# A change to a kernel

A Trainium2 kernel in raw Bass. Each change is traced through the code before it is run; then its result is given, and at the end why.

## The inputs

From the reference program:

~~~python
D_MODEL = 1024
BATCH = 1
SEQ = 256
DEPTH = 1
HEAD_DIM = 64
MOBA_HEADS = 8
NSA_HEADS = 8
NSA_GROUPS = 2
NSA_HPG = NSA_HEADS // NSA_GROUPS
N_HEADS_TOTAL = MOBA_HEADS + NSA_HEADS
MOBA_WIDTH = MOBA_HEADS * HEAD_DIM
NSA_WIDTH = NSA_HEADS * HEAD_DIM
NSA_KV_WIDTH = NSA_GROUPS * HEAD_DIM
MOBA_BLOCK = 256
MOBA_TOPK = 3
CMP_LEN = 32
CMP_STRIDE = 16
CMP_HIDDEN = 256
SEL_BLOCK = 64
SEL_TOPN = 16
WINDOW = 512
NUM_BUCKETS = 32
MAX_DISTANCE = 1024
Q_CHUNK = 64
EPS = 1e-6
NEG = -1e30
BIG = 1e30
SPLIT_SIZES = (MOBA_WIDTH, MOBA_WIDTH, MOBA_WIDTH, MOBA_WIDTH, NSA_WIDTH, NSA_KV_WIDTH, NSA_KV_WIDTH, NSA_KV_WIDTH, NSA_KV_WIDTH, NSA_KV_WIDTH, NSA_KV_WIDTH, 3 * NSA_HEADS, NSA_WIDTH, 2 * D_MODEL)
IN_WIDTH = sum(SPLIT_SIZES)
DEPTH_2 = 2
GRID_W = 64
CTX_LEN = 256
N_Q_HEADS = 8
N_KV_HEADS = 2
ATTN_WIDTH = N_Q_HEADS * HEAD_DIM
KV_WIDTH = 2 * N_KV_HEADS * HEAD_DIM
CONV_CH = D_MODEL - ATTN_WIDTH
CONF_K = 31
ROPE_AXIS_DIM = HEAD_DIM // 2
Q_BLOCK = 128
def setup_inputs(seed=0):
    out = dict(first_inputs(seed))
    for name, value in second_inputs(seed + 1).items():
        if name != "x":
            out[name + "_2"] = value
    for name, value in third_inputs(seed + 2).items():
        if name != "x":
            out[name + "_3"] = value
    return out
def setup_inputs(seed=0):
    import zlib
    import numpy as np
    out = dict(_drawn_inputs(seed))
    spreads = {}
    factors = {'q_norm_a': 2.928,
     'k_norm_a': 3.3,
     'q_norm_b': 4.051,
     'k_norm_cmp': 5.12,
     'k_norm_sel': 4.935,
     'k_norm_win': 4.574,
     'cmp_pos_k': 5.923,
     'cmp_pos_v': 2.68,
     'ev_q_g_2': 8.0,
     'ev_k_g_2': 8.0,
     'ev_ln_b_2': 4.265,
     'mem_norm_3': 8.0,
     'gla_gate_b_3': 3.329,
     'gla_out_norm_3': 13.427,
     'mem_qk_norm_3': 8.0,
     'conv_b_3': 2.91}
    for name, (base, spread) in spreads.items():
        noise = np.random.default_rng([zlib.crc32(name.encode()), seed]).standard_normal(out[name].shape)
        drawn = base * np.exp(spread * noise) if base else spread * noise
        out[name] = jnp.asarray(drawn.astype(out[name].dtype))
    for name, factor in factors.items():
        out[name] = (out[name] * factor).astype(out[name].dtype)
    return out
~~~

## The kernel

This version passes the check below. Parts that the changes do not touch are left out, as marked.

~~~python
from contextlib import ExitStack
import math
import numpy as np
import concourse.bass as bass
from concourse import mybir
F32 = mybir.dt.float32
ALU = mybir.AluOpType
ACT = mybir.ActivationFunctionType
AX = mybir.AxisListType
D = 1024
S = 256
P = 128
# ... lines 13 to 20 left out
FF_TILES = FF3 // P
# ... lines 22 to 108 left out
class Steps:
# ... lines 110 to 117 left out
    def after(self, name):
        return self.sem, self.planned[name] if self.planned is not None else 1
    def latest(self):
        return self.sem, self.n
def rows_of(w, k0, k1, c0, c1):
    return w[k0 * P:k1 * P, c0:c1].rearrange("(k p) n -> p k n", p=P)
def weight_chunks(A):
    chunks = {}
    def chunk(name, kt, n, *pieces):
        chunks[name] = (len(chunks), kt, n, pieces)
    def whole(name, w, k0, k1, c0, c1):
        chunk(name, k1 - k0, c1 - c0, (0, rows_of(w, k0, k1, c0, c1)))
# ... lines 130 to 158 left out
    for i in range(2):
        chunk(f"ev_glu{i}", 8, 512, (0, rows_of(ev, 0, 8, 768 + 256 * i, 1024 + 256 * i)),
# ... lines 161 to 163 left out
    for i in range(2):
        whole(f"ev_out{i}", A["ev_w_out_2"][0], 0, 8, 512 * i, 512 * i + 512)
    moe(0)
    sc = A["sc_w_in_2"][0]
    for i in range(8):
        chunk(f"sc{i}", 8, 384, *[(P * j, rows_of(sc, 0, 8, 1024 * j + P * i, 1024 * j + P * i + P)) for j in range(3)])
# ... lines 170 to 172 left out
    for l, (name, w, width) in enumerate((("diff", "w_in_diff_3", 2560), ("gla", "w_in_gla_3", 2576))):
# ... lines 174 to 180 left out
        for i in range(FF_TILES // 2):
            chunk(f"up{l}_{i}", 8, 512, (0, rows_of(up, 0, 8, 256 * i, 256 * i + 256)),
# ... lines 183 to 188 left out
def program(nc, A, out, planned):
# ... lines 190 to 199 left out
    with ctx:
# ... lines 201 to 211 left out
        arena = sb("arena", [P, ARENA])
# ... lines 213 to 244 left out
        pe_s, act_s, dve_s, pool_s, sp_s = (Steps(sem(f"{e}_steps"), planned.get(e)) for e in ("pe", "act", "dve", "pool", "sp"))
# ... lines 246 to 252 left out
        def slot(name):
            n, kt, width, _ = chunks[name]
            return ring[:, n % RING, 0:kt * width].rearrange("p (k n) -> p k n", n=width)
# ... lines 256 to 278 left out
            v.wait_ge(*pool_s.after(f"{tag}.rstd"))
            v.tensor_scalar(xn[:, 1, :], x[:, 1, :], stats[:, 5:6], None, ALU.mult).then_inc(*dve_s.signals(f"{tag}.xn1"))
        def normed(tag):
            return [(act_s, f"{tag}.xn0"), (dve_s, f"{tag}.xn1")]
        def norm_in_place_dve(tag, buf):
            v = nc.vector
            for t in range(2):
                v.wait_ge(*dve_s.latest())
                v.tensor_tensor_reduce(out=s_buf[:, :, :].rearrange("p a b -> p (a b)"), in0=buf[:, t, :], in1=buf[:, t, :], scale=1.0,
                                       scalar=0.0, op0=ALU.mult, op1=ALU.add, accum_out=stats[:, 112 + t:113 + t])\
                    .then_inc(*dve_s.signals(*([f"{tag}.ss"] if t else [])))
            v.wait_ge(*pool_s.after(f"{tag}.rstd"))
            for t in range(2):
                v.tensor_scalar(buf[:, t, :], buf[:, t, :], stats[:, 116 + t:117 + t], None, ALU.mult)\
                    .then_inc(*dve_s.signals(f"{tag}.xn{t}"))
        def head_norm_dve(*args, **how):
            for _ in head_norm_parts(*args, **how):
                pass
        def head_norm_parts(tag, buf, n_heads, gain, width=HD, scale=None, before=(), scratch_to=None, p=P, tiles=2):
            v = nc.vector
            waits(v, *before)
            sq = (scratch_to if scratch_to is not None else xn)
            n = n_heads * width
            sq = sq[0:p, 0:tiles, 0:n].rearrange("p t (h d) -> p t h d", d=width)
            q = buf.rearrange("p t (h d) -> p t h d", d=width)
            ss = [stats[0:p, 16 + 24 * i:16 + 24 * i + tiles * n_heads].rearrange("p (t h) -> p t h", h=n_heads) for i in range(3)]
            v.tensor_tensor(sq, q, q, ALU.mult).then_inc(*dve_s.signals())
            yield
            v.wait_ge(*dve_s.latest())
            v.tensor_reduce(ss[0], sq, AX.X, ALU.add).then_inc(*dve_s.signals(f"{tag}.ss"))
            yield
            v.wait_ge(*pool_s.after(f"{tag}.rstd"))
            v.tensor_tensor(q, q, ss[2].unsqueeze(3).to_broadcast([p, tiles, n_heads, width]), ALU.mult)\
                .then_inc(*dve_s.signals())
            for t in range(tiles):
                yield
                v.wait_ge(*dve_s.latest())
                g = gain.unsqueeze(1).to_broadcast([p, n_heads, width])
                if scale is None:
                    v.tensor_tensor(q[:, t], q[:, t], g, ALU.mult).then_inc(*dve_s.signals(*([tag] if t == tiles - 1 else [])))
                else:
                    v.scalar_tensor_tensor(out=q[:, t], in0=q[:, t], scalar=scale, in1=g, op0=ALU.mult, op1=ALU.mult)\
                        .then_inc(*dve_s.signals(*([tag] if t == tiles - 1 else [])))
        def rstd_pool(tag, a, b, c, width, by=dve_s, tile=""):
            g = nc.gpsimd
            g.wait_ge(*by.after(f"{tag}.ss{tile}"))
            g.tensor_scalar(b, a, 1.0 / width, EPS, ALU.mult, ALU.add).then_inc(*pool_s.signals())
            g.wait_ge(*pool_s.latest())
            half = constant("minus_half", b.shape[0]).to_broadcast(list(b.shape))
            g.tensor_tensor(c, b, half, ALU.pow).then_inc(*pool_s.signals(f"{tag}.rstd{tile}"))
        def norm_pool(tag):
            rstd_pool(tag, stats[:, 0:1], stats[:, 2:3], stats[:, 4:5], D, by=act_s, tile="0")
            rstd_pool(tag, stats[:, 1:2], stats[:, 3:4], stats[:, 5:6], D)
        def norm_in_place_pool(tag):
            rstd_pool(tag, stats[:, 112:114], stats[:, 114:116], stats[:, 116:118], D)
        def head_norm_pool(tag, n_heads, width=HD, p=P, tiles=2):
            rstd_pool(tag, *[stats[0:p, 16 + 24 * i:16 + 24 * i + tiles * n_heads] for i in range(3)], width)
        def turn_normed_pe(tag, items, norm):
            for t in range(2):
                waits(nc.tensor, normed(norm)[t])
                for i, (src, _, _, _) in enumerate(items):
                    p, b = i // 2, turn_bank(tag, i // 2)
                    if t == 0 and i % 2 == 0:
                        claim(b)
                    at = 256 * (i % 2) + P * t
                    ins = nc.tensor.transpose(bank[b][:, at:at + P], src(t), ident)
# ... lines 345 to 351 stand in the diff
            waits(nc.tensor, *before)
            for i, (src, dst, _, _) in enumerate(items):
                p, b = i // 2, turn_bank(tag, i // 2)
                if i % 2 == 0:
                    claim(b)
                for t in range(tiles):
                    n = dst.shape[0]
                    at = 256 * (i % 2) + P * t
                    ins = nc.tensor.transpose(bank[b][0:n, at:at + tokens], src(t), constant("ident", tokens)[:, 0:tokens])
                if i % 2 or i == len(items) - 1:
                    ins.then_inc(*pe_s.signals(f"{tag}.T{p}"))
                    lend(b, ((act_s, dve_s)[p % 2], f"{tag}.e{p}"))
        def turn_evac(tag, items, parity, before=(), tokens=P, tiles=2):
            eng, steps = ((nc.scalar, act_s), (nc.vector, dve_s))[parity]
            waits(eng, *before)
            for i, (_, dst, scale, shift) in enumerate(items):
                p, b = i // 2, turn_bank(tag, i // 2)
                if p % 2 != parity:
                    continue
                if i % 2 == 0:
                    eng.wait_ge(*pe_s.after(f"{tag}.T{p}"))
                at, n = 256 * (i % 2), dst.shape[0]
                src = bank[b][0:n, at:at + P * (tiles - 1) + tokens]
                if parity == 0:
                    if scale is None:
                        ins = nc.scalar.activation(dst, src, ACT.Copy)
                    elif shift is None:
                        ins = nc.scalar.activation(dst, src, ACT.Copy, scale=scale)
                    else:
                        ins = nc.scalar.activation(dst, src, ACT.Identity, bias=shift, scale=scale)
                elif scale is None:
                    ins = nc.vector.tensor_copy(dst, src)
                elif shift is None:
                    ins = nc.vector.tensor_scalar(dst, src, scale, None, ALU.mult)
                else:
                    ins = nc.vector.tensor_scalar(dst, src, scale, shift, ALU.mult, ALU.add)
                last = i % 2 or i == len(items) - 1
                ins.then_inc(*steps.signals(*([f"{tag}.e{p}"] if last else [])))
        def turned(tag, items):
            n = (len(items) + 1) // 2
            return [((act_s, dve_s)[p % 2], f"{tag}.e{p}") for p in range(max(0, n - 2), n)]
        def feature_items(src, dst, n, scale=None, shift=None):
            return [(lambda t, k=k: src[:, t, P * k:P * k + P], dst[:, k, :], scale(k) if scale else None,
                     shift(k) if shift else None) for k in range(n)]
        def pair_items(src, dst, n, scale=None):
            return feature_items(src, dst, n, (lambda k: scale) if scale is not None else None)
        def twice_dve(tag, src, dst, heads, before=()):
            waits(nc.vector, *before)
            for t in range(src.shape[1]):
                n = src.shape[0]
                for r in range(2):
                    nc.vector.tensor_copy(dst[:, t, 0:heads * P].rearrange("p (h r d) -> p h r d", r=2, d=HD)[:, :, r],
                                          src[:, t].rearrange("p (h d) -> p h d", d=HD))\
# ... lines 405 to 411 stand in the diff
            waits(t_, *before)
            w = slot(chunk)
            n = n or w.shape[2]
            kt = w.shape[1]
            for t in range(2):
# ... lines 417 to 423 stand in the diff
                lend(b, (by[t], f"{name}.free{t}"))
        def dense_T_pe(name, rhs, blocks, by=(dve_s, dve_s), before=()):
            t_ = nc.tensor
            await_chunk(t_, name)
            waits(t_, *before)
            w = slot(name)
            for t in range(2):
                b = acc_banks(name) + t
                claim(b)
                for j in range(2 * t, min(2 * t + 2, blocks)):
                    for k in range(8):
                        ins = t_.matmul(bank[b][:, 256 * (j % 2):256 * (j % 2) + 256], w[:, k, P * j:P * j + P], rhs[:, k, :],
                                        start=(k == 0), stop=(k == 7), skip_group_check=True)
                ins.then_inc(*pe_s.signals(f"{name}.acc{t}", *([f"used {name}"] if t else [])))
                lend(b, (by[t], f"{name}.free{t}"))
        def copy_acc(name, dst, tiles, before=()):
            for t in tiles:
                eng, steps = ((nc.scalar, act_s), (nc.vector, dve_s))[t]
                waits(eng, *before)
                eng.wait_ge(*pe_s.after(f"{name}.acc{t}"))
                d = dst(t)
                src = bank[acc_banks(name) + t][:, 0:d.shape[-1]]
                ins = nc.scalar.activation(d, src, ACT.Copy) if t == 0 else nc.vector.tensor_copy(d, src)
                ins.then_inc(*steps.signals(f"{name}.free{t}"))
        def score_bank(i):
            return bank[(4, 5, 2)[i % 3]]
        def biased(i, n):
            return s_buf[:, :, :].rearrange("p a (b c) -> p (a b) c", c=S)[:, i % 3, 0:n]
        def exponentials(i, n):
            if n <= S:
                return p_buf[:, :, :].rearrange("p a (b c) -> p (a b) c", c=S)[:, i % 3, 0:n]
            return (p_buf[:, 0, 0:n], p_buf[:, 1, 0:n], s_buf[:, 1, 0:n])[i % 3]
        def attention_pe(tag, units, before=(), also=None):
            t_ = nc.tensor
            waits(t_, *before)
            claim(0, 1, 2, 3, 4, 5, 6, 7)
            for i in range(len(units) + 3):
                if i < len(units):
                    u = units[i]
                    if i >= 3:
                        steps, name = (dve_s, f"{tag}.s{i - 3}") if units[i - 3]["bias"] is not None else (act_s, f"{tag}.p{i - 3}")
                        t_.wait_ge(*steps.after(name))
                    t_.matmul(score_bank(i)[:, 0:u["keys"]], u["q"], u["k"], start=True, stop=True)\
                        .then_inc(*pe_s.signals(f"{tag}.qk{i}"))
                if 2 <= i < len(units) + 2:
                    j, u = i - 2, units[i - 2]
                    if u["valid"] is not None:
                        t_.wait_ge(*dve_s.after(f"{tag}.v{j}"))
                    else:
                        t_.wait_ge(*act_s.after(f"{tag}.p{j}"))
                    if j >= 2:
                        t_.wait_ge(*act_s.after(f"{tag}.pt{j - 2}"))
                    p = exponentials(j, u["keys"])
                    for k in range(-(-u["keys"] // P)):
                        n = min(P, u["keys"] - P * k)
                        ins = t_.transpose(bank[6 + j % 2][0:n, P * k:P * k + P], p[:, P * k:P * k + n], ident)
                    ins.then_inc(*pe_s.signals(f"{tag}.T{j}"))
                if i >= 3:
                    j, u = i - 3, units[i - 3]
                    t_.wait_ge(*act_s.after(f"{tag}.pt{j}"))
                    if j >= 2:
                        t_.wait_ge(*dve_s.after(f"{tag}.o{j - 2}"))
                    for k, v in enumerate(u["v"]):
                        n = min(P, u["keys"] - P * k)
                        ins = t_.matmul(bank[j % 2][:, 0:v.shape[-1]], pT_buf[0:n, j % 2, P * k:P * k + P], v,
                                        start=(k == 0), stop=(k == len(u["v"]) - 1))
# ... lines 490 to 498 left out
        def attention_act(tag, units, before=(), also=None):
            a = nc.scalar
            waits(a, *before)
            for i in range(len(units) + 3):
                if 2 <= i < len(units) + 2:
# ... lines 504 to 507 left out
                    kt = -(-u["keys"] // P)
                    n = min(P, u["keys"])
                    a.activation(pT_buf[0:n, j % 2, 0:kt * P], bank[6 + j % 2][0:n, 0:kt * P], ACT.Copy)\
                        .then_inc(*act_s.signals(f"{tag}.pt{j}"))
                if i < len(units):
# ... lines 513 to 517 left out
                    src = biased(i, n) if u["bias"] is not None else score_bank(i)[:, 0:n]
# ... lines 519 to 522 left out
        def attention_dve(tag, units, before=(), also=None):
# ... lines 524 to 527 left out
            for i in range(len(units) + 3):
                if i >= 3 and units[i - 3]["factor"] is not None:
                    v.wait_ge(*dve_s.after(f"{tag}.r{i - 3}"))
                    v.tensor_tensor(weight(i - 3), one_over(i - 3), units[i - 3]["factor"], ALU.mult).then_inc(*dve_s.signals(f"{tag}.f{i - 3}"))
                if i < len(units):
# ... lines 533 to 535 left out
                    if u["bias"] is not None:
# ... lines 537 to 544 left out
                if 1 <= i <= len(units) and units[i - 1]["valid"] is not None:
# ... lines 546 to 553 left out
                if i >= 3:
                    j, u = i - 3, units[i - 3]
                    f = one_over(j) if u["factor"] is None else weight(j)
                    v.wait_ge(*dve_s.after(f"{tag}.r{j}" if u["factor"] is None else f"{tag}.f{j}"))
# ... lines 558 to 570 left out
        def pair(xT, h, t=None):
            v = xT[HD * (h % 2):HD * (h % 2) + HD, h // 2, :]
            return v if t is None else v[:, P * t:P * t + P]
        def residual_dve(name, half, gate=None):
            v = nc.vector
            for t in range(2):
# ... lines 577 to 579 left out
                if gate is not None:
# ... lines 581 to 590 left out
        for l, name in enumerate(("diff", "gla")):
# ... lines 592 to 698 left out
        load_n.update(x=16, const=16, cols=16, rows=16, side=16 * 5, bias=32)
        def block1_act():
# ... lines 701 to 711 left out
            turn_evac("h1", h1_items, 0)
# ... lines 713 to 745 left out
            for z in (ZA, ZB):
                v = p1[:, :, z:z + 512]
                a.activation(v, v, ACT.Silu).then_inc(*act_s.signals(f"silu{z}"))
# ... lines 749 to 760 left out
            turn_evac("hctx", hctx_items, 0)
            turn_evac("m", m_items, 0)
        def block1_dve():
# ... lines 764 to 769 left out
            turn_evac("h1", h1_items, 1)
            def head_norm(name, c0, heads, piece):
                v.wait_ge(*dve_s.latest())
                v.wait_ge(*act_s.after(f"in{piece}.free0"))
                head_norm_dve(name, p1[:, :, c0:c0 + HD * heads], heads, row(0, name), scratch_to=s_buf)
# ... lines 775 to 825 left out
            v.wait_ge(*act_s.after(f"silu{ZB}"))
# ... lines 827 to 855 left out
            turn_evac("hctx", hctx_items, 1)
# ... lines 857 to 867 left out
        def block1_pe():
            t_ = nc.tensor
            loaded(t_, "const")
            turn_normed_pe("h1", h1_items, "n1")
            def project(i, before=()):
                dense_pe(f"in{i}", lambda k: hT[:, k, :], before=before)
            project(5, before=turned("h1", h1_items))
# ... lines 875 to 917 left out
            for dst, at, i in ((bank[7][0:64, 0:64], (0, 64), 0), (bank[7][0:15, 64:128], (0, 15), 1), (bank[7][0:15, 128:192], (32, 47), 1)):
                for j in range(2):
                    c0 = 64 * (2 * i + j)
                    ins = t_.matmul(dst, pT_buf[:, 0, c0 + at[0]:c0 + at[1]], w2[:, i, j, :], start=(j == 0), stop=(j == 1), skip_group_check=True)
# ... lines 922 to 933 left out
            turn_pe("qb", qb_items, before=[(dve_s, "twice w")])
            turn_pe("qa", qa_items, before=[(dve_s, "k_norm_a")])
            project(7)
            attention_pe("b1", units1, before=turned("qa", qa_items) + turned("qb", qb_items) + [(dve_s, "cmp.kTc")],
                         also=ada_pe)
            for i in range(4):
                if i == 1:
                    turn_pe("y", y_items, before=[(dve_s, f"y{QB}")])
                dense_pe(f"gm{i}", lambda k: hT[:, k, :], by=(act_s, act_s))
# ... lines 943 to 946 left out
            for w in range(2):
                for i in range(2):
                    dense_pe(f"branch_{'ab'[w]}{i}", lambda k, w=w: yT[:, 4 * w + k, :], chunk=f"branch_{'ab'[w]}", by=(dve_s, dve_s),
                             before=turned("y", y_items), c0=512 * i, n=512, last=(i == 1))
            turn_pe("hctx", hctx_items, before=[(dve_s, "nctx.xn1")])
            turn_pe("m", m_items, before=[(dve_s, "merged11")])
            for i in range(2):
                dense_pe(f"out1_{i}", lambda k: hT[:, k, :], by=(dve_s, dve_s), before=turned("m", m_items))
# ... lines 955 to 968 left out
        catT = view(12920, 8, S)
# ... lines 970 to 972 left out
        def scale_col(l, i, k):
            return scales[:, 24 * l + 8 * i + k:24 * l + 8 * i + k + 1]
        def gate_banks(l):
            other = 2 - acc_banks(("ev_own", "sc0")[l])
            return 4, 5, other, other + 1
        def gates_pe(l):
            waits(nc.tensor, (dve_s, "scales"))
            for i, at in enumerate(gate_banks(l)):
                claim(at)
                for b in range(4):
                    k = 4 * (i % 2) + b
                    ins = nc.tensor.matmul(bank[at][:, P * b:P * b + P], mod[:, l, (2, 5)[i // 2], k, 0:1].to_broadcast([P, P]), ident,
                                           start=True, stop=True, skip_group_check=True)
                ins.then_inc(*pe_s.signals(f"gate{l}{i}"))
                lend(at, (act_s, f"gate{l}{i}"))
        def gates_act(l):
            waits(nc.scalar, (dve_s, ("out1_1.x1", "moe0.x3")[l]))
            for i, at in enumerate(gate_banks(l)):
                nc.scalar.wait_ge(*pe_s.after(f"gate{l}{i}"))
                nc.scalar.activation(gates[:, i // 2, 512 * (i % 2):512 * (i % 2) + 512], bank[at][:, :], ACT.Copy)\
                    .then_inc(*act_s.signals(f"gate{l}{i}"))
        hx_items = feature_items(xn, hT, 8, scale=lambda k: scale_col(0, 0, k), shift=lambda k: shift_col(0, 0, k))
        hctx_items = feature_items(ctx_raw, ctxT, 8, scale=lambda k: scale_col(0, 1, k), shift=lambda k: shift_col(0, 0, k, 1))
        h2_items = [feature_items(xn, hT, 8, scale=lambda k, l=l: scale_col(l, 2, k), shift=lambda k, l=l: shift_col(l, 3, k)) for l in range(2)]
        twice_ctx, twice_own = p_buf[:, :, 0:256], p_buf[:, :, 256:512]
        kx_items = pair_items(twice_ctx, kxT[:, :, 0:S], 2) + pair_items(twice_own, kxT[:, :, S:2 * S], 2)
        qx_items = pair_items(qx, qxT, 4, -ATT_SCALE)
        o_items = feature_items(qx, catT, 4)
        units2 = []
        for h in range(8):
            g, lo = h // 4, HD * (h % 2)
            for t in range(2):
                units2.append(unit(pair(qxT, h, t), kxT[lo:lo + HD, g, :], [kv[:, k, P + HD * g:P + HD * g + HD] for k in range(4)],
                                   512, qx[:, t, HD * h:HD * h + HD]))
        def even_pe():
            t_ = nc.tensor
            own, other = (lambda k: hT[:, k, :]), (lambda k: ctxT[:, k, :])
            dense_pe("ev_ctx", other, chunk="ev_kv", before=turned("hctx", hctx_items), last=False)
            gates_pe(0)
            turn_pe("hx", hx_items, before=normed("n2"))
            dense_pe("ev_own", own, chunk="ev_kv", before=turned("hx", hx_items))
            dense_T_pe("ev_glu0", hT, 4, by=(dve_s, act_s))
            dense_pe("ev_q", own)
            dense_T_pe("ev_glu1", hT, 4, by=(dve_s, act_s))
            turn_pe("qx", qx_items, before=[(dve_s, "rope q")])
            turn_pe("kx", kx_items, before=[(dve_s, "twice own")])
            def layer_norm_sums(step):
                if step == LN_AT:
                    waits(t_, (pool_s, "conv0"), (dve_s, "conv3"))
                    for k in range(4):
                        ins = t_.matmul(bank[3][:, 0:S], ones128, cv[:, k, :], start=(k == 0), stop=(k == 3))
                    ins.then_inc(*pe_s.signals("ln0"))
                elif step == LN_AT + 3:
                    waits(t_, (act_s, "cv sq"))
                    for t in range(2):
                        for k in range(4):
                            ins = t_.matmul(bank[3][:, t:t + 1], cv_sq[:, k, P * t:P * t + P], constant("one"), start=(k == 0), stop=(k == 3),
                                            skip_group_check=True)
                    ins.then_inc(*pe_s.signals("ln1"))
                elif step == LN_AT + 6:
                    waits(t_, (pool_s, "ln.rstd"))
                    for t in range(2):
                        ins = t_.matmul(bank[3][:, P * t:P * t + P], stats[:, 64 + t:65 + t].to_broadcast([P, P]), ident, start=True, stop=True,
                                        skip_group_check=True)
                    ins.then_inc(*pe_s.signals("ln2"))
            attention_pe("b2", units2, before=turned("kx", kx_items) + turned("qx", qx_items), also=layer_norm_sums)
# ... lines 1039 to 1045 stand in the diff
            copy_acc("ev_ctx", lambda t: kv[:, t, :], [0], before=[(dve_s, "out1_1.x1")])
            turn_evac("hx", hx_items, 0, before=[(dve_s, "scales")])
            gates_act(0)
            copy_acc("ev_own", lambda t: kv[:, 2 + t, :], [0])
            for i in range(2):
                a.wait_ge(*pe_s.after(f"ev_glu{i}.acc1"))
                a.activation(pT_buf[:, i, :], bank[acc_banks(f"ev_glu{i}") + 1][:, :], ACT.Sigmoid).then_inc(*act_s.signals(f"ev_glu{i}.free1"))
                if i == 0:
                    copy_acc("ev_q", lambda t: qx[:, t, :], [0])
            turn_evac("qx", qx_items, 0)
            turn_evac("kx", kx_items, 0)
            def squares(step):
                if step == LN_AT + 2:
                    a.wait_ge(*dve_s.after("cv centred"))
                    a.activation(cv_sq, cv, ACT.Square).then_inc(*act_s.signals("cv sq"))
            attention_act("b2", units2, before=[(dve_s, "glu1")], also=squares)
            turn_evac("o2", o_items, 0)
            a.wait_ge(*dve_s.after("ln y"))
            for k in range(4):
                a.activation(catT[:, 4 + k, :], cv[:, k, :], ACT.Silu, bias=col("ev_ln_b_2", k), scale=col("ev_ln_g_2", k))\
                    .then_inc(*act_s.signals(*(["ln silu"] if k == 3 else [])))
        LN_AT = 11
        def conv31(taps, tiles):
            v = nc.vector
            for tap in taps:
                for k in tiles:
                    w = col("ev_conv_w_2", 4 * tap + k)
                    src = glu[:, k, tap:tap + S]
                    if tap == taps[0]:
                        v.wait_ge(*dve_s.latest())
                    else:
                        v.wait_ge(dve_s.sem, dve_s.n - (len(tiles) - 1))
                    if tap:
                        ins = v.scalar_tensor_tensor(out=cv[:, k, :], in0=src, scalar=w, in1=cv[:, k, :], op0=ALU.mult, op1=ALU.add)
                    else:
                        ins = v.tensor_scalar(cv[:, k, :], src, w, col("ev_conv_b_2", k), ALU.mult, ALU.add)
                    ins.then_inc(*dve_s.signals(*([f"conv{k}"] if tap == CONF_K - 1 else [])))
        def rope_dve(tag, buf, heads, tmp):
            v = nc.vector
            q = buf.rearrange("p t (h d) -> p t h d", d=HD)
            x1, x2 = q[:, :, :, 0:32], q[:, :, :, 32:64]
            n = 2 * heads * 32
            t1, t2 = (tmp[:, i, 0:n].rearrange("p (t h d) -> p t h d", h=heads, d=32) for i in range(2))
            trig = [constant(c).rearrange("p (t d) -> p t d", d=32).unsqueeze(2).to_broadcast([P, 2, heads, 32]) for c in ("cos", "sin")]
            v.wait_ge(*dve_s.latest())
            for o, a, b in ((t1, x1, trig[1]), (t2, x2, trig[1]), (x1, x1, trig[0]), (x2, x2, trig[0])):
                for t in range(2):
                    v.tensor_tensor(o[:, t], a[:, t], b[:, t], ALU.mult).then_inc(*dve_s.signals())
                v.wait_ge(*dve_s.latest())
            v.tensor_tensor(x1, x1, t2, ALU.subtract).then_inc(*dve_s.signals())
            v.tensor_tensor(x2, x2, t1, ALU.add).then_inc(*dve_s.signals(tag))
            v.wait_ge(*dve_s.latest())
        def even_dve():
            v = nc.vector
            norm_dve("n2")
            v.memset(glu, 0.0).then_inc(*dve_s.signals())
            copy_acc("ev_ctx", lambda t: kv[:, t, :], [1])
            turn_evac("hx", hx_items, 1)
            copy_acc("ev_own", lambda t: kv[:, 2 + t, :], [1])
            v.wait_ge(*dve_s.latest())
            loaded2(v, "rows1")
            v.wait_ge(*pe_s.after("hx.T3"))
            head_norm_dve("ev_k_g", kv[:, :, 0:P], 2, row(1, "ev_k_g_2"), scratch_to=s_buf4, tiles=4, before=[(act_s, "ev_own.free0")])
            rope_dve("rope k", kv[:, 2:4, 0:P], 2, s_buf)
            twice_dve("twice ctx", kv[:, 0:2, 0:P], twice_ctx, 2)
            twice_dve("twice own", kv[:, 2:4, 0:P], twice_own, 2)
# ... lines 1112 to 1125 left out
            def conv_and_norm(step):
# ... lines 1127 to 1134 left out
                elif step == LN_AT + 4:
                    v.wait_ge(*pe_s.after("ln1"))
                    v.tensor_copy(stats[:, 16:18], bank[3][:, 0:2]).then_inc(*dve_s.signals("ln.ss"))
                elif step == LN_AT + 6:
                    v.wait_ge(*pe_s.after("ln2"))
                    v.tensor_tensor(cv, cv, bank[3][:, 0:S].unsqueeze(1).to_broadcast([P, 4, S]), ALU.mult).then_inc(*dve_s.signals("ln y"))
            attention_dve("b2", units2, also=conv_and_norm)
            turn_evac("o2", o_items, 1)
# ... lines 1143 to 1151 left out
        def even_pool():
# ... lines 1153 to 1160 left out
            head_norm_pool("ln", 1, width=512)
# ... lines 1162 to 1195 left out
        def moe_pool(l):
            waits(nc.gpsimd, ((act_s, "ln silu"), (dve_s, "moe0.x3"))[l])
# ... lines 1198 to 1290 left out
        def moe_pe(l):
# ... lines 1292 to 1294 left out
            waits(t_, *turned(f"h{tag}", h2_items[l]))
# ... lines 1296 to 1381 left out
        def short_pe():
            gates_pe(1)
            turn_pe("hs", hs_items, before=normed("ns"))
            for i in range(8):
                dense_T_pe(f"sc{i}", hT, 3, before=turned("hs", hs_items) if i == 0 else ())
            for i in range(2):
                dense_pe(f"sc_out{i}", lambda k: scT[:, k, :], by=(dve_s, dve_s), before=[(dve_s, "sc6.free0")], late=[(dve_s, "sc7.free0")])
# ... lines 1389 to 1431 left out
        MQ = (2304, 2320)
# ... lines 1433 to 1446 left out
        mix_items = [feature_items(p3[l][:, :, 0:768], hT, 6) + feature_items(p3[l][:, :, MQ[l]:MQ[l] + 256], hT[:, 6:8], 2) for l in range(2)]
# ... lines 1448 to 1478 left out
        def gla_z_pe():
            t_ = nc.tensor
            waits(t_, *turned("gl", gl_items))
# ... lines 1482 to 1515 left out
        def gla_pe():
            t_ = nc.tensor
            claim(0, 1, 2, 3, 4, 5)
            waits(t_, *turned("past", past_items), *turned("future", future_items))
# ... lines 1520 to 1541 left out
            for b in range(4):
                lend(b, (dve_s, "gla o7"))
# ... lines 1544 to 1599 left out
        def gla_dve():
# ... lines 1601 to 1625 left out
            head_norm_dve("gla norm", p[:, :, 0:768], NH3, row(2, "gla_out_norm_3"), width=DV)
            v.wait_ge(*dve_s.latest())
            v.wait_ge(*act_s.after("silu r"))
# ... lines 1629 to 1632 left out
        def down_bank(l, half, t):
            last = acc_banks(f"up{l}_{FF_TILES // 2 - 1}")
            return (2 - last if half == 0 else last) + t
        def ffn_pe(l):
# ... lines 1637 to 1639 left out
            for i in range(FF_TILES // 2):
                dense_T_pe(f"up{l}_{i}", hT, 4, by=(act_s, act_s), before=turned(tag, hf_items[l]) if i == 0 else ())
                if (l, i) == (0, MEMKV1_AFTER - 1):
                    turn_pe("hm1", hm_items[1], before=[(dve_s, "nm1.xn1")])
                if (l, i) == (0, MEMKV1_AFTER):
                    dense_pe("memkv1", lambda k: hmT[1][:, k, :], before=turned("hm1", hm_items[1]))
# ... lines 1646 to 1666 left out
        def ffn_act(l):
# ... lines 1668 to 1672 left out
            for i in range(n + 1):
# ... lines 1674 to 1685 left out
                if (l, i) == (0, MEMKV1_AFTER - 1):
                    turn_evac("hm1", hm_items[1], 0)
                if (l, i) == (0, MEMKV1_AFTER):
                    copy_acc("memkv1", lambda t: mkv[1][:, t, :], [0])
        def ffn_dve(l):
# ... lines 1691 to 1697 left out
            for i in range(n + 1):
# ... lines 1699 to 1719 left out
                if (l, i) == (0, MEMKV1_AFTER - 1):
                    turn_evac("hm1", hm_items[1], 1)
                if (l, i) == (0, MEMKV1_AFTER):
                    copy_acc("memkv1", lambda t: mkv[1][:, t, :], [1])
                    v.wait_ge(*dve_s.latest())
                    head_norm_dve("mem k1", mkv[1][:, :, 0:256], 4, row(2, "mem_qk_norm_3", 128 + 64, 64), before=[(act_s, "memkv1.free0"), (pe_s, "hf0.T3")])
# ... lines 1726 to 1730 left out
        name3 = (("diff", 5), ("gla", 6))
        def third_pool():
# ... lines 1733 to 1742 left out
            head_norm_pool("diff q", 12)
            head_norm_pool("diff k", 12)
            head_norm_pool("diff norm", 6, width=P)
            g.wait_ge(*dve_s.after("diff norm"))
# ... lines 1747 to 1752 left out
            head_norm_pool("gla norm", NH3, width=DV)
# ... lines 1754 to 1756 left out
        def third_act():
            a = nc.scalar
            norm_act("na0", [(dve_s, "final.x0")])
            turn_evac("ha0", ha_items[0], 0)
            piece3(0, 4, 0)
            turn_evac("hm0", hm_items[0], 0)
# ... lines 1763 to 1771 left out
            attention_act("diff", diff_units)
            attention_act("mem0", mem_units[0])
            turn_evac("mix0", mix_items[0], 0)
            ffn_act(0)
            norm_act("na1", [(dve_s, "down0.x10")])
            turn_evac("ha1", ha_items[1], 0)
# ... lines 1778 to 1788 left out
            a.activation(r, r, ACT.Silu).then_inc(*act_s.signals("silu r"))
# ... lines 1790 to 1793 left out
            turn_evac("mix1", mix_items[1], 0)
            ffn_act(1)
        def third_dve():
            v = nc.vector
            norm_dve("na0")
            turn_evac("ha0", ha_items[0], 1)
# ... lines 1800 to 1802 left out
            turn_evac("hm0", hm_items[0], 1)
# ... lines 1804 to 1807 left out
            v.wait_ge(*pe_s.after("hm0.T3"))
            head_norm("mem q0", p3[0][:, :, MQ[0]:MQ[0] + 256], 4, row(2, "mem_qk_norm_3", 0, 64), "diff4.free0")
            piece3(0, 0, 1)
            copy_acc("memkv0", lambda t: mkv[0][:, t, :], [1])
            head_norm("mem k0", mkv[0][:, :, 0:256], 4, row(2, "mem_qk_norm_3", 64, 64), "memkv0.free0")
            piece3(0, 1, 1)
            head_norm("diff q", p3[0][:, :, 0:768], 12, row(2, "diff_qk_norm_3", 0, 64), "diff1.free0")
            for i in range(2):
                lv = [row(2, "diff_lambda_3", 64 * (2 * i + j), 64) for j in range(2)]
                v.tensor_tensor_reduce(out=s_buf[:, i, 0:64], in0=lv[0], in1=lv[1], scale=1.0, scalar=0.0, op0=ALU.mult, op1=ALU.add,
                                       accum_out=stats[:, 120 + i:121 + i]).then_inc(*dve_s.signals(*(["lam sums"] if i else [])))
            piece3(0, 2, 1)
            head_norm("diff k", p3[0][:, :, 768:1536], 12, row(2, "diff_qk_norm_3", 64, 64), "diff2.free0")
            turn_evac("mq0", mem_items[0], 1)
            loaded2(v, "bias3")
            v.memset(table3[0:64, :, 128:192], MASKED).then_inc(*dve_s.signals())
            piece3(0, 3, 1)
            v.wait_ge(*act_s.after("lam exps"))
            v.scalar_tensor_tensor(out=minus_lam, in0=stats[:, 123:124], scalar=-0.2, in1=stats[:, 122:123], op0=ALU.add, op1=ALU.subtract)\
                .then_inc(*dve_s.signals())
            turn_evac("dq", diff_items, 1)
            v.wait_ge(*dve_s.latest())
            v.wait_ge(*act_s.after("diff3.free0"))
            attention_dve("diff", diff_units)
            v.wait_ge(*dve_s.latest())
            diff_norm = head_norm_parts("diff norm", p3[0][:, :, 0:768], 6, row(2, "diff_out_norm_3"), width=P, scale=0.8)
            attention_dve("mem0", mem_units[0], also=lambda step: next(diff_norm, None))
            v.wait_ge(*dve_s.latest())
            turn_evac("mix0", mix_items[0], 1)
            residual_dve("out3_0_0", 0)
            residual_dve("out3_0_1", 1)
            ffn_dve(0)
            norm_dve("na1")
            turn_evac("ha1", ha_items[1], 1)
            piece3(1, 4, 1)
            piece3(1, 5, 1)
            turn_evac("gl", gl_items, 1)
            head_norm("mem q1", p3[1][:, :, MQ[1]:MQ[1] + 256], 4, row(2, "mem_qk_norm_3", 128, 64), "gla5.free0")
            piece3(1, 0, 1)
            turn_evac("mq1", mem_items[1], 1)
            gla_gate_dve()
            piece3(1, 1, 1)
            gla_decay_dve()
            piece3(1, 3, 1)
            turn_evac("past", past_items, 1)
            piece3(1, 2, 1)
            turn_evac("future", future_items, 1)
            gla_states_dve()
            attention_dve("mem1", mem_units[1])
            gla_dve()
            turn_evac("mix1", mix_items[1], 1)
            residual_dve("out3_1_0", 0)
            residual_dve("out3_1_1", 1)
            ffn_dve(1)
        def third_pe():
            def project(l, i, before=()):
                dense_pe(f"{name3[l][0]}{i}", lambda k: hT[:, k, :], before=before)
            def out3(l):
                for i in range(2):
                    dense_pe(f"out3_{l}_{i}", lambda k: hT[:, k, :], by=(dve_s, dve_s), before=turned(f"mix{l}", mix_items[l]))
            turn_normed_pe("ha0", ha_items[0], "na0")
            project(0, 4, turned("ha0", ha_items[0]))
            turn_pe("hm0", hm_items[0], before=[(dve_s, "nm0.xn1")])
            project(0, 0)
            dense_pe("memkv0", lambda k: hmT[0][:, k, :], before=turned("hm0", hm_items[0]))
            project(0, 1)
            project(0, 2)
            turn_pe("mq0", mem_items[0], before=[(dve_s, "mem k0")])
            project(0, 3)
            turn_pe("dq", diff_items, before=[(dve_s, "diff k")])
            attention_pe("diff", diff_units, before=turned("dq", diff_items) + [(act_s, "diff3.free0")])
            attention_pe("mem0", mem_units[0], before=turned("mq0", mem_items[0]))
            turn_pe("mix0", mix_items[0], before=[(dve_s, "diff norm")])
            out3(0)
            ffn_pe(0)
            turn_normed_pe("ha1", ha_items[1], "na1")
            project(1, 4, turned("ha1", ha_items[1]))
            project(1, 5)
            turn_pe("gl", gl_items, before=[(act_s, "gla4.free0"), (dve_s, "gla4.free1")])
            project(1, 0)
            turn_pe("mq1", mem_items[1], before=[(dve_s, "mem q1")])
            gla_z_pe()
            project(1, 1)
            gla_sums_pe()
            project(1, 3)
            turn_pe("past", past_items, before=[(dve_s, "kie")])
            project(1, 2)
            turn_pe("future", future_items, before=[(dve_s, "ke")])
            gla_states_pe()
            attention_pe("mem1", mem_units[1], before=turned("mq1", mem_items[1]))
            gla_pe()
            turn_pe("mix1", mix_items[1], before=[(dve_s, "mixed1")])
            out3(1)
            ffn_pe(1)
        def load_plain(sp, name):
            n, kt, width, pieces = chunks[name]
            for c0, src in pieces:
                sp.dma_start(slot(name)[:, :, c0:c0 + src.shape[2]], src).then_inc(landed[n % RING], 16)
        def moe_parts(l):
            return [f"moe{l}_{e}{w}" for e in range(N_EXPERTS) for w in ("g0", "g1", "u0", "u1", "d0", "d1")]
        def load_moe(sp, l):
            parts = moe_parts(l)
            first = chunks[parts[0]][0]
            for c in range(RING):
                sp.wait_ge(*pe_s.after(f"used {names[first + c - RING]}"))
                load_plain(sp, parts[c])
            def part(c, i, expert):
                w = A[("moe_w_gate_2", "moe_w_up_2", "moe_w_down_2")[(c % 6) // 2]][l]
                s = (first + c) % RING
                sp.wait_ge(moe_used, 12 * i + (96 * l + c + 1))
                src = w[bass.ds(expert, 1), 512 * (c % 2):512 * (c % 2) + 512, :].rearrange("e (k p) n -> p (e k) n", p=P)
                sp.dma_start(ring[:, s, :].rearrange("p (k n) -> p k n", n=D), src).then_inc(landed[s], 16)
            with sp.Fori(0, N_EXPERTS // 2 - 1) as i:
                for c in range(12):
                    part(c, i, 2 * i + (1 + c // 6))
            for c in range(6):
                part(c, N_EXPERTS // 2 - 1, N_EXPERTS - 1)
        @block.sync
        def _(sp):
            skip = set(moe_parts(0) + moe_parts(1))
            sp.dma_start(x[:, :, :], A["x"][0].rearrange("(t p) d -> p t d", p=P)).then_inc(s_load["x"], 16)
            sp.dma_start(const[:, :], A["const"]).then_inc(s_load["const"], 16)
            sp.dma_start(cols[:, :], A["cols"]).then_inc(s_load["cols"], 16)
            for name in names:
                n = chunks[name][0]
                if name in skip:
                    if name.endswith("_0g0"):
                        load_moe(sp, int(name[3]))
                    continue
                if n >= RING:
                    before = names[n - RING]
                    if before in skip:
                        sp.wait_ge(moe_used, 96 * int(before[3]) + 96 - RING + n - chunks[f"moe{before[3]}_15d1"][0])
                    else:
                        sp.wait_ge(*pe_s.after(f"used {before}"))
                load_plain(sp, name)
            sp.wait_ge(*dve_s.after('down1.x11'))
            sp.dma_start(out[0].rearrange("(t p) d -> p t d", p=P), x[:, :, :]).then_inc(s_load["x"], 16)
            sp.wait_ge(s_load["x"], 32)
        @block.gpsimd
        def _(pool):
# ... lines 1949 to 2001 left out
~~~

## The check

Each version is built for the chip and then run in the instruction-level simulator with its race detector on. The run must end, and the outputs must be finite and agree with the reference within bounds. A version can fail by a data race, a semaphore race, a deadlock, NaN or inf, wrong values, a read of memory that it has not written, or a refusal by the build. The simulator fills memory that was never written with NaN and refuses most reads of bytes that still belong to an earlier tile. The race detector takes semaphore waits and drains, with what follows from them, as order. Queue order serves between TensorE's matmuls and transposes, except in the row-tile case below; on another engine it does not order a compute instruction's write after an earlier compute instruction's read, whatever the distance. It also counts as data races, when nothing orders them, two engines on one PSUM bank and 32-partition quadrant, reads included; two matmuls from different row tiles of one tiling mode into one bank and quadrant; and two Pool instructions in which different Q7 cores both read or both write the same 16 partitions, the cores being counted from each operand's start partition. A wait on an engine's compute instruction covers its earlier compute instructions. Most reads of SBUF or PSUM bytes last written under another tensor's name are refused, padding included.

## Change 1, to the kernel above

~~~diff
--- before.py
+++ after.py
@@ -345,7 +345,7 @@
                     if t and i % 2:
                         ins.then_inc(*pe_s.signals(f"{tag}.T{p}"))
                         lend(b, ((act_s, dve_s)[p % 2], f"{tag}.e{p}"))
-        IN_FOUR_BANKS = ("h1", "hmoe0", "hmoe1", "ha0", "ha1", "hf0", "hf1")
+        IN_FOUR_BANKS = ("h1", "hmoe0", "hmoe1", "ha0", "ha1", "hf0", "hf1", "hctx", "hm0", "hm1", "y", "m", "mix0", "mix1")
         def turn_bank(tag, pair_no):
             return 4 + pair_no if tag in IN_FOUR_BANKS else 6 + pair_no % 2
         def turn_pe(tag, items, before=(), tokens=P, tiles=2):
@@ -405,7 +405,7 @@
                         .then_inc(*dve_s.signals(*([tag] if r and t == src.shape[1] - 1 else [])))
         def acc_banks(name):
             return 2 * (acc_order.index(name) % 2)
-        def dense_pe(name, lhsT, chunk=None, by=(act_s, dve_s), before=(), c0=0, n=None, last=True, late=()):
+        def dense_pe(name, lhsT, chunk=None, by=(act_s, dve_s), before=(), c0=0, n=None, last=True, late=(), late_k=None):
             t_ = nc.tensor
             chunk = chunk or name
             await_chunk(t_, chunk)
@@ -417,7 +417,7 @@
                 b = acc_banks(name) + t
                 claim(b)
                 for k in range(kt):
-                    if k == kt - 1:
+                    if k == (kt - 1 if late_k is None else late_k):
                         waits(t_, *late)
                     ins = t_.matmul(bank[b][:, 0:n], lhsT(k)[:, P * t:P * t + P], w[:, k, c0:c0 + n], start=(k == 0), stop=(k == kt - 1))
                 ins.then_inc(*pe_s.signals(f"{name}.acc{t}", *([f"used {chunk}"] if t and last else [])))
@@ -1039,7 +1039,7 @@
             lend(3, (dve_s, "ln y"))
             turn_pe("o2", o_items, before=[(dve_s, "b2.o15")])
             for i in range(2):
-                dense_pe(f"ev_out{i}", lambda k: catT[:, k, :], by=(dve_s, dve_s), before=turned("o2", o_items) + [(act_s, "ln silu")])
+                dense_pe(f"ev_out{i}", lambda k: catT[:, k, :], by=(dve_s, dve_s), before=turned("o2", o_items), late=[(act_s, "ln silu")], late_k=4)
         def even_act():
             a = nc.scalar
             norm_act("n2", [(dve_s, "out1_1.x0")])
~~~

### Trace

1. Hunks in order.
   - Hunk 1 adds `hctx`, `hm0`, `hm1`, `y`, `m`, `mix0`, `mix1` to `IN_FOUR_BANKS`. Their transposes move from banks 6/7 alternating to banks 4..7, for both PE and the evacuation.
   - Hunk 2 adds `late_k=None` to `dense_pe`.
   - Hunk 3 places the `late` waits at `late_k` when given, else at `kt - 1`.
   - Hunk 4 moves `(act_s, "ln silu")` for `ev_out0/1` from `before` to `late` with `late_k=4`.

2. Bank numbers. `mix_items` has 6+2=8 items; `out1` and `branch` read eight feature tiles. The waits on `hm0.T3` name four pairs. For 8 items, p runs 0,1,2,3, so `4 + pair_no` gives 4,5,6,7, inside eight banks. Columns are `256 * (i % 2) + P * t`: pair 0 uses 0..511 of bank 4, exactly 2 KiB. Could PE and the evacuation disagree? Both call `turn_bank(tag, i // 2)`, so no.

3. Engine pairing. Pair p is evacuated by parity `p % 2`: ACT has banks 4 and 6, DVE 5 and 7. The lend is `lend(b, ((act_s, dve_s)[p % 2], f"{tag}.e{p}"))`, the same parity. While ACT reads bank 4 after `T0`, PE writes bank 5; these are distinct banks, so no collision as the Trainium skill's PSUM page defines it.

4. Does removing the reuse stall lose an order? Formerly pair 2 claimed bank 6 and so waited for `e0`. Consumers wait on `turned`: for n=4, p in range(2,4), that is `e2` on ACT and `e3` on DVE. A wait on an engine's compute instruction covers its earlier compute instructions, so `e0` and `e1` are included. Destination writes such as `hT` still wait on `T{p}`, which follows the earlier `hT` matmuls in PE's queue. Closed.

5. New users of banks 4 and 5, place by place.
   - `y` comes after `attention_pe("b1")`, which claims 0..7. `claim(4)` then depends on a lend in lines left out. `gates_pe(0)` already claimed 4 and 5 later, so those banks are returned to the same mechanism, though the lend itself is unseen.
   - `hctx` claims 4..7, of them 6 and 7 from `y.e2` and `y.e3`, and `m` claims them from `hctx.e0..e3`. ACT runs `turn_evac("hctx", hctx_items, 0)` then `turn_evac("m", m_items, 0)`, the PE order. No cycle appears there.
   - `gates_pe(0)` claims 4 and 5, now lent by `m.e0` and `m.e1`. `out1` already waits for `m` through `turned`, so nothing waits backwards.
   - `hm0` follows `ha0`, already on 4..7. ACT and DVE evacuate `ha0` before `hm0`.
   - `mix0` follows `attention_pe("mem0")`, which claims all eight; `hf0` then claims 4..7 from `mix0`.
   - `hm1` stands between `up0` groups. `hf0` is evacuated before the first `up0`, and `down_bank` yields only 0..3.

6. Does `mix1` meet GLA on banks 4 and 5? `gla_pe` does `claim(0, 1, 2, 3, 4, 5)`; the printed lend covers `range(4)` at `gla o7`. Any lend of 4 and 5 falls in lines left out. `mix1` is also preceded by `before=[(dve_s, "mixed1")]`; DVE reaches that after its `gla_dve` work and `gla norm`, so DVE reads of the GLA banks are covered by it. ACT reads of 4 or 5 cannot be checked. This stays the least visible place.

7. Hunk 3 for old callers. `sc_out` passes `late` but no `late_k`, so the wait is at `kt - 1` = 7 as before. Callers with `late=()` wait for nothing.

8. `ev_out`. The chunk is `whole(..., 0, 8, ...)`, kt=8. For i=0, t=0: k=0..3 read `catT[:, 0..3]`, written by `o_items = feature_items(qx, catT, 4)`, two pairs; `turned` gives `e0` and `e1`, both kept in `before`. k=4 first reads `catT[:, 4]`, written by the ACT Silu into `catT[:, 4 + k, :]`; the wait on `ln silu`, signalled at the last k=3, precedes it. t=1 repeats the wait. For k=7 all four Silus are covered.

9. Can starting k=0 earlier race on the accumulator bank? Accumulators lie in 0..3, and `claim(b)` precedes the matmuls. Bank 3 was lent by `lend(3, (dve_s, "ln y"))`, whose instruction is the last printed reader. The final `o2` evacuations follow the DVE attention loop, covering its reads of banks 0 and 1. The Silus read `cv`, not PSUM.

10. Can the mid-group wait hang? ACT goes `turn_evac("o2", ...)`, `ln y`, Silus; none needs `ev_out`. No other matmul enters between k=3 and k=4, so `start=(k == 0)` still clears the bank's bits once and the sum continues. Closed.

11. Forecast: no fault is found in printed lines. The riskiest new access is `mix1` (and `y`) writing banks 4 and 5, guarded by `claim(b)`, for `mix1` plus `mixed1`; what remains is the unseen lends. The `catT[:, 4]` read is closed by `late_k=4`. A pass is expected, with a PSUM race the likeliest alternative.

Verdict before the run: it passes the check (chance of passing: 88 in 100).

### Result

The version failed with a data race.

~~~text
RaceCondition: Single-core race (core 0)
READ(arena) without proper synchronization with prior op WRITE(arena) which is DVE instruction #1189, but this READ is only synchronized with DVE instructions through #1187.
Prior Instruction I-4349 : DVE TensorScalarPtr wait:S[pe_steps]>=571 out=[dt.float32@arena_set+2496:[[15408, 128], [1, 64]]] in=[dt.float32@bank0_set:[[512, 128], [1, 64]], dt.float32@stats_set+98:[[128, 128], [1, 1]]] op0=AluOpType.mult reverse0=False op1=AluOpType.bypass reverse1=False apply_transpose=False is_tensor_scalar_addr=False is_scalar_tensor_tensor=False is_tensor_tensor_scan=False negate_second_output=False  update:S[dve_steps]++1
Current Instruction I-8738 :  PE Matmult out=[dt.float32@bank7_set+256:[[512, 128], [1, 128]]] in=[dt.float32@const_set:[[800, 128], [1, 128]], dt.float32@arena_set+2432:[[15408, 128], [1, 128]]] start_tensor_calc=True stop_tensor_calc=True is_transpose=True tile_size=(128, 128) tile_position=(0, 0) 
~~~

## Trying a fix

The PE transpose into `bank7_set+256` reads `arena_set+2432`, 128 columns; DVE #1189 writes the upper 64 at 2496, and PE is ordered only through #1187. `MQ[0]` is 2304, so with `p3[0]` likely at arena 0 the read is `mix0` item 7, t=0, and the write is head 3's output, from bank 0: `mem0.o6`. `mix0` waits only for `diff norm`, whose parts end at step 4 of the mem0 loop; `o6` comes at step 9. Before, pair 3 reclaimed bank 7 through `mix0.e1`, a DVE evacuation after the whole attention. Adding `mix0` to `IN_FOUR_BANKS` removed that. The repair must order PE after mem0's last output, `o7`, and the `turn_pe` call is where that source belongs. `mix1` waits for `mixed1`, after `attention_dve("mem1", ...)`, so needs nothing.

~~~diff
--- before.py
+++ after.py
@@ -1878,5 +1878,5 @@
             attention_pe("diff", diff_units, before=turned("dq", diff_items) + [(act_s, "diff3.free0")])
             attention_pe("mem0", mem_units[0], before=turned("mq0", mem_items[0]))
-            turn_pe("mix0", mix_items[0], before=[(dve_s, "diff norm")])
+            turn_pe("mix0", mix_items[0], before=[(dve_s, "diff norm"), (dve_s, "mem0.o7")])
             out3(0)
             ffn_pe(0)
~~~

Four heads by two tiles make eight units, so `mem0.o7` is the last output and covers `o6`. It needs only PE work queued before `mix0`, so no cycle arises, and the four-bank layout stays. The unit count and the signal's name rest on left-out lines, though `b2.o15` and the `o{j - 2}` waits support them. Later risks are `hm1` between the `up0` groups and `mix1` on the GLA banks 4 and 5, whose lends are unseen. Chance of passing: 89 in 100.

The patched version passed the check.

The run confirms that ordering PE after `mem0.o7` cures the race, and that the name exists; it tested no hunk alone, and the version was not run on a chip. Pairs 0 to 2, which read only columns 0 to 767, now wait too, an overlap given up. "It needs only PE work" is false: `o7` also needs ACT's `pt7`. "waits only for `diff norm`" leaves out PE's earlier waits: `attention_pe` waits for `o{j - 2}`, so with eight units PE already had `mem0.o5`, and `o6` and `o7` were left open. That `diff norm` ends at step 4 of the mem0 loop assumes that `also`, called in left-out lines, runs once a step. That DVE #1189 is `mem0.o6` is inferred from its bank and columns, since the list of memory units is left out.

## Why change 1 failed

A wait covers DVE's earlier instructions and nothing after them, by the check's rule, so `diff norm` says nothing of outputs written later. In the passing kernel the claim of a reused bank supplied that order as a side effect. The Trainium skill's page "Trainium Architecture — The Big Picture" says that engines run in parallel and synchronize only through semaphores, so a chip could read stale data (not run).

The trace in hindsight. Step 4 went wrong. It noted "Formerly pair 2 claimed bank 6 and so waited for `e0`", then tested only consumers and destinations. It did not ask what pair 3's claim after `e1` had ordered for the transposes' sources, and it closed the matter. Step 5 treated `mix0` only as a question of banks, although `mix_items` prints two sources and `before` names only `diff norm`.

The printed `also=lambda step: next(diff_norm, None)` shows the norm running inside the memory attention: `head_norm_parts` has five parts, while `range(len(units) + 3)` leaves outputs to later steps.

Step 6 used `mixed1` only as cover for DVE's reads of the GLA banks and did not ask about the sources of `mix1` either. Step 11 ranked unseen PSUM lends as the main risk; the race was in SBUF. Its concern about `mix1` did not fail the patched version, which keeps those banks.

To carry over. When a change removes a wait, such as the claim of a reused PSUM bank, list everything that the wait ordered. Check that the sources, the destinations and the banks of the instructions behind it are still ordered by what remains, whether by a direct wait or by one that follows from others.
